# A change to a kernel

A Trainium2 kernel in Tile for eight cores. Each change is traced through the code before it is run; then its result is given, and at the end why.

## The inputs

From the reference program:

~~~python
D_MODEL = 1024
BATCH = 1
SEQ = 1024
DEPTH = 2
CHUNK = 64
N_AB = (DEPTH + 1) // 2
N_C = DEPTH // 2
RMS_EPS = 1e-6
RG_WIDTH = D_MODEL
RG_BLOCKS = 16
RG_BLOCK = RG_WIDTH // RG_BLOCKS
RG_CONV = 4
RG_C = 8.0
HG_HEADS = 8
HG_DK = D_MODEL // HG_HEADS
HG_DV = D_MODEL // HG_HEADS
HG_KW = HG_HEADS * HG_DK
HG_VW = HG_HEADS * HG_DV
AB_SPLITS = (RG_WIDTH, RG_WIDTH, HG_KW, HG_KW, HG_VW, HG_VW)
AB_IN = sum(AB_SPLITS)
AB_OUT = RG_WIDTH + HG_VW
RW_HEAD = 64
RW_HEADS = D_MODEL // RW_HEAD
RW_WIDTH = RW_HEADS * RW_HEAD
RW_DECAY_LORA = 64
RW_AAA_LORA = 64
RW_GN_EPS = 64e-5
kernel_name = "hybrid_rglru_hgrn2_rwkv7_trunk"
_first_inputs = setup_float32
_narrow_inputs = setup_float32
~~~

The reference program's inputs, by name, type and shape, before any split over the cores:

~~~text
x: bfloat16 [1, 1024, 1024]
pre_norm: bfloat16 [2, 1024]
post_norm: bfloat16 [2, 1024]
ab_w_in: bfloat16 [1, 1024, 6144]
ab_w_out: bfloat16 [1, 2048, 1024]
rg_conv_w: bfloat16 [1, 4, 1024]
rg_conv_b: bfloat16 [1, 1024]
rg_w_a: bfloat16 [1, 16, 64, 64]
rg_b_a: bfloat16 [1, 1024]
rg_w_x: bfloat16 [1, 16, 64, 64]
rg_b_x: bfloat16 [1, 1024]
rg_lambda: bfloat16 [1, 1024]
hg_lower_bounds: bfloat16 [3, 1024]
hg_out_norm: bfloat16 [1, 128]
rw_mu: bfloat16 [1, 6, 1024]
rw_w_in: bfloat16 [1, 4, 1024, 1024]
rw_w_out: bfloat16 [1, 1024, 1024]
rw_w0: bfloat16 [1, 1024]
rw_w1: bfloat16 [1, 1024, 64]
rw_w2: bfloat16 [1, 64, 1024]
rw_a0: bfloat16 [1, 1024]
rw_a1: bfloat16 [1, 1024, 64]
rw_a2: bfloat16 [1, 64, 1024]
rw_k_k: bfloat16 [1, 1024]
rw_k_a: bfloat16 [1, 1024]
rw_r_k: bfloat16 [1, 16, 64]
rw_ln_w: bfloat16 [1, 1024]
rw_ln_b: bfloat16 [1, 1024]
~~~

## The kernel

This version passes the check below. Parts that the changes do not touch are left out, as marked.

~~~python
import math
from contextlib import ExitStack
import numpy as np
import concourse.bass as bass
from concourse import mybir
from concourse.libnrt import PhysicalAddress, get_dma_mask_from_physical, logical_to_physical_core_id
CORES = ("core_a", "core_b", "hbm")
BF = mybir.dt.bfloat16
F32 = mybir.dt.float32
AF = mybir.ActivationFunctionType
OP = mybir.AluOpType
AX = mybir.AxisListType
RG = [list(range(8))]
LN_HALF = math.log(0.5)
DECAY = math.exp(-0.5)
def input_shard_spec():
    ch = CORES
    return {
        "x": (None, ch, None),
        "rg_conv_w": (None, None, ch), "rg_conv_b": (None, ch), "rg_b_a": (None, ch),
        "rg_b_x": (None, ch), "rg_lambda": (None, ch), "hg_lower_bounds": (None, ch),
        "rw_w0": (None, ch), "rw_a0": (None, ch), "rw_k_k": (None, ch), "rw_k_a": (None, ch),
        "rw_ln_w": (None, ch), "rw_ln_b": (None, ch), "rg_w_a": (None, ch, None, None),
        "rg_w_x": (None, ch, None, None), "rw_r_k": (None, ch, None),
        "rw_w2": (None, None, ch), "rw_a2": (None, None, ch),
    }
# ... lines 27 to 44 left out
DBG = None
def phys_of(arm, logical):
    return PhysicalAddress.from_phys(logical_to_physical_core_id(logical, arm.node_id_4, trn_type="TRN2"), node_id=arm.node_id_4)
def send_mask(arm, src, dst):
    return get_dma_mask_from_physical(*(logical_to_physical_core_id(c, arm.node_id_4, trn_type="TRN2") for c in (src, dst)))
def kernel(tc, ins, outs):
# ... lines 51 to 62 left out
    with st:
        P = st.enter_context(tc.sbuf_pool(name="persist", bufs=1))
        st.enter_context(stp)
        st.enter_context(stb)
        st.enter_context(st1)
        st.enter_context(st2)
        PS = stp.enter_context(tc.psum_pool(name="ps", bufs=1))
        WB = stb.enter_context(tc.sbuf_pool(name="weights", bufs=1))
        W = st1.enter_context(tc.sbuf_pool(name="work1", bufs=1, side="right"))
        cnt = [0]
        def T(pool, shape, dt, tag, bufs=1):
            cnt[0] += 1
            return pool.tile(shape, dt, name=f"{tag}_{cnt[0]}", tag=tag, bufs=bufs)
        def PJ():
            return T(PS, [128, 2, 512], F32, "pj", 2)
        def MM(dt=F32):
            return T(PS, [128, 512 if dt == F32 else 1024], dt, "mm", 4)
        def FT(n=1024):
            return T(W, [128, n], F32, "F", 5)
        def BT(n=1024):
            return T(W, [128, n], BF, "B", 9)
        def flat(ps):
            return ps[:].rearrange("p h f -> p (h f)")
        def v3(t, j=128):
            return t[:].rearrange("p (c j) -> p c j", j=j)
        def fl(t):
            return t[:].rearrange("p a b -> p (a b)")
        def dump(ap):
            t = T(P, [128, 1024], BF, "dump", 1)
            ve.tensor_copy(out=t[:], in_=ap)
            sy.dma_start(out=outs[0][0, 128 * ndump[0]:128 * ndump[0] + 128, :], in_=t[:])
            ndump[0] += 1
        EX = {n: T(P, [128, 8, 128], BF, "ex_" + n) for n in ("hr", "orr", "hid", "k", "r", "v", "g", "y")}
        EX["halo"] = T(P, [8, 1024], BF, "ex_halo")
        xT = T(WB, [128, 4, 8, 2, 128], BF, "big0")
        stc = ExitStack()
        st.enter_context(stc)
        cc = stc.enter_context(tc.collective(replica_groups=RG, shared_outs=[t[:] for t in EX.values()] + [xT[:]], sems=len(EX) + 4))
        sem_of = dict(zip(EX, cc.sems))
        def exchange(nm, src, **pat):
            dst = EX[nm]
            n = cc.remote_dma_broadcast_einops(dst[:], src, remote_sem=sem_of[nm], **pat)
            cc.wait_inc(sem_of[nm], n, acquire=[dst[:]])
            return dst
        def gather_x(j, src):
            sem = cc.sems[len(EX) + j]
            n = cc.remote_dma_broadcast_einops(xT[:, j], src, remote_sem=sem, repeat="R p k f -> S p R k f")
            cc.wait_inc(sem, n, acquire=[xT[:, j]])
        def a2a(nm, src):
            return exchange(nm, src[:], rearrange="R p S f -> S p R f")
        sync_dep = mybir.DependencyInfo(mybir.DependencyClass.Sync, mybir.DependencyReason.DATA)
        nosync_dep = mybir.DependencyInfo(mybir.DependencyClass.NoSync, mybir.DependencyReason.DATA)
        paced = []
        def paced_load(dst, src, n):
            k = 8 // n
            for q in range(n):
                d = sy.dma_start(out=dst[:, k * q:k * q + k, :], in_=src[:, k * q:k * q + k, :])
                if len(paced) > 1:
                    tc.add_manual_dep(d.ins, paced[-2].ins.name, sync_dep, reason="bounded prefetch")
                paced.append(d)
        x0 = T(P, [128, 1024], BF, "x0")
        sy.dma_start(out=x0[:], in_=ins["x"][0])
        C = T(P, [128, C_END], BF, "C")
# ... lines 126 to 129 left out
        def load_w(s):
            src = ins["ab_w_in"][0][:, bass.ds(pid * 128 + 1024 * s, 128)].rearrange("(k p) n -> p k n", p=128)
            return sy.dma_start(out=wi[:, :, s, :], in_=src)
# ... lines 133 to 139 left out
        def small(c0, n, src, t=spb):
            sy.dma_start(out=t[:, c0:c0 + n], in_=src)
# ... lines 142 to 185 left out
        def load_wr(m, tag):
            wr[m] = T(WB, [128, 8, 1024], BF, tag)
            paced_load(wr[m], ins["rw_w_in"][0, m].rearrange("(k p) d -> p k d", p=128), 4)
# ... lines 189 to 192 left out
        def col(c):
            return sp[:, c:c + 1]
# ... lines 195 to 200 left out
        def D1(c):
            return sc[:, c:c + 1]
# ... lines 203 to 210 left out
        man = ExitStack()
        st.enter_context(man)
        man.enter_context(tc.manual_schedule(engines={mybir.EngineType.Activation}))
        def lnexp():
            ac.preload_act_table_set("natural_log_exp_and_others")
        def silutanh():
            ac.preload_act_table_set("silu_and_others")
# ... lines 218 to 235 left out
        tc.add_manual_dep(late.ins, last.ins.name, sync_dep, reason="x first")
# ... lines 237 to 266 left out
        def proj_part(ps, sec, ks):
            for k in ks:
                for h in range(2):
                    pe.matmul(ps[:, h, :], lhsT=wi[:, k, sec, :], rhs=xT[:, k // 2, 4 * h:4 * h + 4, k % 2, :], start=(k == 0), stop=(k == 7))
        manpe = ExitStack()
        st.enter_context(manpe)
        manpe.enter_context(tc.manual_schedule(engines={mybir.EngineType.PE}))
        ps_f, ps_q = PJ(), PJ()
        proj_part(ps_f, 3, range(0, 2))
# ... lines 276 to 282 left out
        H = [slice(0, 512), slice(512, 1024)]
# ... lines 284 to 301 left out
        def split_exp(Gv, n, j):
            d = FT()
            dv = d[:].rearrange("p (c e j) -> p c e j", e=2, j=j)
            ref = Gv[:, :, 0, j - 1:j].to_broadcast([128, n, j])
            po.tensor_tensor(out=dv[:, :, 0, :], in0=ref, in1=Gv[:, :, 0, :], op=OP.subtract)
            po.tensor_tensor(out=dv[:, :, 1, :], in0=Gv[:, :, 1, :], in1=ref, op=OP.subtract)
            e = BT()
            ac.activation(out=e[:], in_=d[:], func=AF.Exp)
            return e
        def kq(e, j):
            o = BT()
            ov, ev = (t[:].rearrange("p (c e j) -> p c e j", e=2, j=j) for t in (o, e))
            kv, qv = (t[:].rearrange("p (c e j) -> p c e j", e=2, j=j) for t in (k1, qs))
            ve.tensor_tensor(out=ov[:, :, 0, :], in0=ev[:, :, 0, :], in1=kv[:, :, 0, :], op=OP.mult)
            ve.tensor_tensor(out=ov[:, :, 1, :], in0=ev[:, :, 1, :], in1=qv[:, :, 1, :], op=OP.mult)
            return o
# ... lines 318 to 339 left out
        KT = T(W, [128, 8, 128], BF, "KT")
# ... lines 341 to 362 left out
        V = T(W, [128, 8, 128], BF, "V")
# ... lines 364 to 390 left out
        U = T(W, [128, 8, 128], BF, "U")
        for g in range(2):
# ... lines 393 to 397 left out
            for t in ts:
                if t == 0:
                    ve.tensor_copy(out=U[:, 0, :], in_=zs[t])
                else:
                    lastu = ve.scalar_tensor_tensor(out=U[:, t, :], in0=U[:, t - 1, :], scalar=aend[:, t:t + 1], in1=zs[t], op0=OP.mult, op1=OP.add)
        hgm = C[:, C_HG:C_HG + 128].unsqueeze(1).to_broadcast([128, 4, 128])
# ... lines 404 to 417 left out
        tc.add_manual_dep(hsc.ins, lastu.ins.name, nosync_dep, reason="state chain first")
# ... lines 419 to 423 left out
        H = [slice(0, 512), slice(512, 1024)]
# ... lines 425 to 451 left out
        X = st2.enter_context(tc.sbuf_pool(name="work2", bufs=1, reuse_waits="tile", side="right"))
# ... lines 453 to 463 left out
        def F2(n=1024):
            return T(X, [128, n], F32, "F2", 1)
        def B2(n=1024):
            return T(X, [128, n], BF, "B2", 16)
# ... lines 468 to 476 left out
        for h in range(2):
            for k in range(8):
                pe.matmul(pm[h][:], lhsT=hr[:, k, :], rhs=wo[0][:, k, 512 * h:512 * h + 512], start=(k == 0), stop=False)
        for h in range(2):
            for k in range(8):
                pe.matmul(pm[h][:], lhsT=orr[:, k, :], rhs=wo[1][:, k, 512 * h:512 * h + 512], start=False, stop=(k == 7))
        wro = T(P, [128, 8, 1024], BF, "big2")
        paced_load(wro, ins["rw_w_out"][0].rearrange("(k p) d -> p k d", p=128), 4)
        H = [slice(0, 512), slice(512, 1024)]
        def rms2(srcs, c0):
            for h in range(2):
                jk = B2()
                ac.activation(out=jk[:, H[h]], in_=srcs[h], func=AF.Square, accum_out=D1(c0 + h))
            ve.tensor_tensor(out=D1(c0 + 2), in0=D1(c0), in1=D1(c0 + 1), op=OP.add)
            ac.activation(out=D1(c0 + 2), in_=D1(c0 + 2), func=AF.Ln, scale=1.0 / 1024, bias=D1(eps6))
            ac.activation(out=D1(c0 + 2), in_=D1(c0 + 2), func=AF.Exp, scale=-0.5)
            return D1(c0 + 2)
        pmw = F2()
        for h in range(2):
            ve.tensor_tensor(out=pmw[:, H[h]], in0=pm[h][:], in1=rows[:, 0, H[h]], op=OP.mult)
        r1 = rms2([pm[0][:], pm[1][:]], 32)
        x1 = T(P, [128, 1024], F32, "x1")
        x1w = B2()
        u1 = T(X, [128, 1024], BF, "u1")
        for h in range(2):
            ve.scalar_tensor_tensor(out=x1[:, H[h]], in0=pmw[:, H[h]], scalar=r1, in1=x0[:, H[h]], op0=OP.mult, op1=OP.add)
        ve.tensor_tensor(out=x1w[:, H[0]], in0=x1[:, H[0]], in1=rows[:, 1, H[0]], op=OP.mult)
        r2 = rms2([x1[:, H[0]], x1[:, H[1]]], 36)
        po.tensor_tensor(out=x1w[:, H[1]], in0=x1[:, H[1]], in1=rows[:, 1, H[1]], op=OP.mult)
        ve.tensor_scalar(out=u1[:], in0=x1w[:], scalar1=r2, scalar2=None, op0=OP.mult)
        hrow = exchange("halo", u1[127:128, :], repeat="R p f -> S (R p) f")
        pd, pu = [MM(), MM()], [MM(), MM()]
        dmat = C[:, C_D:C_D + 128]
        uT, dT = T(X, [128, 1024], BF, "uT"), T(X, [128, 1024], BF, "dT")
        for rhs, pp, dst, eng in ((dmat, pd, dT, ve), (ident, pu, uT, ac)):
            for h in range(2):
                for k in range(4):
                    pe.matmul(pp[h][:, 128 * k:128 * k + 128], lhsT=u1[:, 512 * h + 128 * k:512 * h + 128 * k + 128], rhs=rhs, start=(k == 0), stop=(k == 3))
                if eng is ac:
                    ac.activation(out=dst[:, H[h]], in_=pp[h][:], func=AF.Copy)
                else:
                    ve.tensor_copy(out=dst[:, H[h]], in_=pp[h][:])
        def mix(m, eng):
            t = B2()
            eng.tensor_tensor(out=t[:], in0=dT[:], in1=mu[:, m].rearrange("p a b -> p (a b)"), op=OP.mult)
            eng.tensor_tensor(out=t[:], in0=t[:], in1=uT[:], op=OP.add)
            c0 = v3(t)[:, :, 0]
            eng.tensor_tensor(out=c0, in0=c0, in1=fix[:, m, :], op=OP.add)
            return t
        silutanh()
        ph = MM()
        for k in range(8):
            pe.matmul(ph[:, 0:128], lhsT=wl[:, k, :], rhs=uT[:, 128 * k:128 * k + 128], start=(k == 0), stop=False)
        for k in range(8):
            pe.matmul(ph[:, 0:128], lhsT=wlm[:, k, :], rhs=dT[:, 128 * k:128 * k + 128], start=False, stop=False)
        phal = MM()
        for k in range(8):
            pe.matmul(phal[:, k:k + 1], lhsT=hrow[:, 128 * k:128 * k + 128], rhs=hal[:], start=True, stop=True)
        hcol = T(X, [128, 8], BF, "hcol")
        fix = T(X, [128, 4, 8], F32, "fix")
        ve.tensor_copy(out=hcol[:], in_=phal[:, 0:8])
        ve.tensor_tensor(out=fix[:], in0=muc[:, 0:4, :], in1=phal[:, 0:8].unsqueeze(1).to_broadcast([128, 4, 8]), op=OP.mult)
        for k in range(8):
            pe.matmul(ph[:, 0:1], lhsT=wlm[:, k, :], rhs=hcol[:, k:k + 1], start=False, stop=(k == 7))
        hid = T(X, [128, 128], BF, "hidt")
        ac.activation(out=hid[0:64, :], in_=ph[0:64, 0:128], func=AF.Tanh)
        ac.activation(out=hid[64:128, :], in_=ph[64:128, 0:128], func=AF.Copy)
        hf = fl(exchange("hid", hid[:], repeat="R p f -> S p R f"))
        mixes = {m: mix(m, ve) for m in (1, 3, 0, 2)}
        def send(nm, src):
            return cc.remote_dma_broadcast_einops(EX[nm][:], src[:], remote_sem=sem_of[nm], rearrange="R p S f -> S p R f")
        def recv(nm, n):
            cc.wait_inc(sem_of[nm], n, acquire=[EX[nm][:]])
            return EX[nm]
        def snd():
            return T(X, [128, 8, 128], BF, "snd", 2)
        def proj_piece(m, pp, s_):
            o = slice(128 * (s_ % 4), 128 * (s_ % 4) + 128)
            for k in range(8):
                pe.matmul(pp[s_ // 4][:, o], lhsT=wr[m][:, k, 128 * s_:128 * s_ + 128], rhs=mixes[m][:, 128 * k:128 * k + 128],
                          start=(k == 0 and s_ % 4 == 0), stop=(k == 7 and s_ % 4 == 3))
        def proj_half(m, pp, h):
            for k in range(8):
                pe.matmul(pp[:], lhsT=mixes[m][:, 128 * k:128 * k + 128], rhs=wr[m][:, k, 512 * h:512 * h + 512], start=(k == 0), stop=(k == 7))
        mandv = ExitStack()
        st.enter_context(mandv)
        mandv.enter_context(tc.manual_schedule(engines={mybir.EngineType.DVE}))
        pj = PJ()
        pk = [pj[:, 0, :], pj[:, 1, :]]
        sk = snd()
        for s_ in range(6):
            proj_piece(1, pk, s_)
        ac.activation(out=fl(sk)[:, H[0]], in_=pk[0], func=AF.Copy)
        thz = T(X, [128, 8, 129], F32, "thz")
        po.memset(thz[:, :, 0:1], 0.0)
        tha = B2()
        for h in range(2):
            pz = MM()
            pe.matmul(pz[:], lhsT=w2[0:64, :], rhs=hf[0:64, H[h]], start=True, stop=True)
            ac.activation(out=thz[:, 4 * h:4 * h + 4, 1:129], in_=pz[:].rearrange("p (c t) -> p c t", t=128), func=AF.Tanh, scale=0.5, bias=D1(14))
        pas = [MM(), MM()]
        for h in range(2):
            pe.matmul(pas[h][:], lhsT=w2[64:128, :], rhs=hf[64:128, H[h]], start=True, stop=True)
        for s_ in range(6, 8):
            proj_piece(1, pk, s_)
        ac.activation(out=fl(sk)[:, H[1]], in_=pk[1], func=AF.Copy)
        nk = send("k", sk)
        for h in range(2):
            ac.activation(out=tha[:, H[h]], in_=pas[h][:], func=AF.Tanh, scale=0.5, bias=D1(15))
        lnexp()
        Rc = T(X, [128, 8, 129], F32, "Rc")
        ac2 = T(X, [128, 2, 8], F32, "ac2")
        alr = T(X, [128, 8], F32, "alr")
        kp, hb, ksq, rn, kk = B2(), B2(), B2(), F2(), B2()
        def dscan(h):
            t4 = slice(4 * h, 4 * h + 4)
            ve.tensor_scalar(out=thz[:, t4, 1:129], in0=thz[:, t4, 1:129], scalar1=1.0, scalar2=None, op0=OP.add)
            ve.tensor_tensor_scan(out=fl(Rc)[:, 516 * h:516 * h + 516], data0=rm129[:, 516 * h:516 * h + 516],
                                  data1=fl(thz)[:, 516 * h:516 * h + 516], initial=0.0, op0=OP.mult, op1=OP.add)
        def dcentre(h):
            t4 = slice(4 * h, 4 * h + 4)
            ve.tensor_copy(out=ac2[:, 0, t4], in_=Rc[:, t4, 64])
            ve.tensor_tensor(out=Rc[:, t4], in0=Rc[:, t4], in1=ac2[:, 0, t4].unsqueeze(2).to_broadcast([128, 4, 129]), op=OP.subtract)
        dscan(0)
        dcentre(0)
        ve.tensor_scalar(out=kp[:], in0=tha[:], scalar1=D1(16), scalar2=D1(17), op0=OP.mult, op1=OP.add)
        dscan(1)
        ve.tensor_scalar(out=hb[:], in0=tha[:], scalar1=0.5, scalar2=0.5, op0=OP.mult, op1=OP.add)
        sg = snd()
        pg = [MM(), MM()]
        for h in range(2):
            proj_half(3, pg[h], h)
        rck = recv("k", nk)
        kr = fl(rck)
        for h in range(2):
            ve.tensor_tensor(out=ksq[:, H[h]], in0=kr[:, H[h]], in1=kr[:, H[h]], op=OP.mult)
            po.tensor_tensor(out=kp[:, H[h]], in0=kp[:, H[h]], in1=kr[:, H[h]], op=OP.mult)
        dcentre(1)
        pns = [MM(), MM()]
        for h in range(2):
            pe.matmul(pns[h][:], lhsT=blkk[:], rhs=ksq[:, H[h]], start=True, stop=True)
            ve.tensor_scalar(out=rn[:, H[h]], in0=pns[h][:], scalar1=1e-24, scalar2=None, op0=OP.max)
        EA, ER, EI = B2(), B2(), B2()
        def ei(h):
            t4 = slice(4 * h, 4 * h + 4)
            ac.activation(out=v3(EI)[:, t4], in_=Rc[:, t4, 1:129], func=AF.Exp, scale=0.5 * DECAY)
        def ea(h):
            t4 = slice(4 * h, 4 * h + 4)
            ac.activation(out=v3(EA)[:, t4], in_=Rc[:, t4, 0:128], func=AF.Exp, scale=-0.5 * DECAY)
        def rnorm(h):
            ac.activation(out=rn[:, H[h]], in_=rn[:, H[h]], func=AF.Ln, scale=1e9)
            ac.activation(out=rn[:, H[h]], in_=rn[:, H[h]], func=AF.Exp, scale=-0.5, bias=D1(lnhk))
        ac.activation(out=fl(sg)[:, H[0]], in_=pg[0][:], func=AF.Copy)
        ei(0)
        ea(0)
        ac.activation(out=fl(sg)[:, H[1]], in_=pg[1][:], func=AF.Copy)
        ng = send("g", sg)
        rnorm(0)
        rnorm(1)
        ei(1)
        ea(1)
        ac.activation(out=v3(ER), in_=Rc[:, :, 1:129], func=AF.Exp, scale=-0.5 * DECAY)
        SC = T(WB, [128, 8, 2, 4, 128], BF, "big0")
        BB = T(WB, [128, 8192], BF, "big1")
        AR = BB[:, 0:2048].rearrange("p (t a j) -> p t a j", t=8, a=2)
        Bt, Kt, BtT, KtT, vt = (BB[:, 2048 + 1024 * i:3072 + 1024 * i].rearrange("p (t j) -> p t j", t=8) for i in range(5))
        yg = BB[:, 7168:8192]
        for h in range(2):
            t4 = slice(4 * h, 4 * h + 4)
            po.tensor_tensor(out=Kt[:, t4], in0=v3(kp)[:, t4], in1=v3(EI)[:, t4], op=OP.mult)
        for h in range(2):
            t4 = slice(4 * h, 4 * h + 4)
            ve.tensor_tensor(out=hb[:, H[h]], in0=hb[:, H[h]], in1=EI[:, H[h]], op=OP.mult)
            ve.scalar_tensor_tensor(out=kk[:, H[h]], in0=kr[:, H[h]], scalar=col(S_KK), in1=rn[:, H[h]], op0=OP.mult, op1=OP.mult)
            ve.tensor_tensor(out=AR[:, t4, 0, :], in0=v3(kk)[:, t4], in1=v3(EA)[:, t4], op=OP.mult)
            ve.tensor_tensor(out=Bt[:, t4], in0=v3(hb)[:, t4], in1=v3(kk)[:, t4], op=OP.mult)
        mandv.close()
        ve.tensor_tensor(out=ac2[:, 1, 0:7], in0=Rc[:, 0:7, 128], in1=ac2[:, 0, 1:8], op=OP.add)
        ac.activation(out=alr[:, 0:7], in_=ac2[:, 1, 0:7], func=AF.Exp, scale=-0.5 * DECAY)
        manpe.close()
        man.close()
        stp.close()
        PS = st.enter_context(tc.psum_pool(name="ps2", bufs=1, reuse_waits="tile"))
        def M1(dt=F32):
            return T(PS, [128, 512 if dt == F32 else 1024], dt, "m", 6)
        def MW():
            return T(PS, [128, 512], F32, "w", 2)
        def g16(ap):
            return ap.rearrange("p (c j) -> p c j", j=64)
        load = [0.0, 0.0]
        def evac(dst, src, n=512):
            cd, ca = 0.06 + 0.00105 * n, 0.04 + 0.00086 * n
            i = 0 if load[0] + cd <= load[1] + ca else 1
            load[i] += (cd, ca)[i]
            if i == 0:
                ve.tensor_copy(out=dst, in_=src)
            else:
                ac.copy(out=dst, in_=src)
        manpe2 = ExitStack()
        st.enter_context(manpe2)
        pass
        m_first = [M1()]
        NN = T(WB, [128, 16, 2, 2, 128], BF, "big3")
        nfree = list(range(16))
        XX = T(X, [128, 4, 8, 128], BF, "mu")
        mA = C[:, C_MA:C_MA + 128].unsqueeze(1).unsqueeze(1).to_broadcast([128, 2, 2, 128])
        mR = C[:, C_MR:C_MR + 128].unsqueeze(1).unsqueeze(1).to_broadcast([128, 2, 2, 128])
        AtN = C[:, C_NEG:C_NEG + 128]
        got = {}
        def rproj(s_):
            if s_ == 0:
                got["pr"] = [MW(), MW()]
            proj_piece(0, got["pr"], s_)
        def rsend():
            sr = snd()
            for h in range(2):
                evac(fl(sr)[:, H[h]], got["pr"][h][:])
            got["nr"] = send("r", sr)
            recv("g", ng)
        def vproj(h):
            if h == 0:
                got["sv"] = snd()
            pp = MW()
            proj_half(2, pp, h)
            evac(fl(got["sv"])[:, H[h]], pp[:])
            if h == 1:
                got["nv"] = send("v", got["sv"])
                recv("r", got["nr"])
                for h in range(2):
                    t4 = slice(4 * h, 4 * h + 4)
                    ve.tensor_tensor(out=AR[:, t4, 1, :], in0=EX["r"][:, t4], in1=v3(ER)[:, t4], op=OP.mult)
                    load[0] += 0.34
        def vcentre():
            recv("v", got["nv"])
            vr = fl(EX["v"])
            vm = T(X, [128, 16], F32, "vm")
            ve.tensor_reduce(out=vm[:], in_=g16(vr), axis=AX.X, op=OP.add)
            ve.tensor_scalar(out=vm[:], in0=vm[:], scalar1=1.0 / 64, scalar2=None, op0=OP.mult)
            ve.tensor_tensor(out=g16(BB[:, 6144:7168]), in0=g16(vr), in1=vm[:].unsqueeze(2).to_broadcast([128, 16, 64]), op=OP.subtract)
            load[0] += 2.5
        def transposed(src, dst):
            p_ = M1(BF)
            for t in range(8):
                pe.transpose(p_[:, 128 * t:128 * t + 128], src[:, t, :], ident)
            evac(dst, p_[:].rearrange("p (t j) -> p t j", t=8), 1024)
        def scores(g, b):
            ps_ = [m_first.pop() if m_first else M1(), M1()]
            for a_ in range(2):
                t = 2 * g + a_
                for lhs, o in ((Bt, 0), (Kt, 128)):
                    for h in range(2):
                        hp = slice(64 * h, 64 * h + 64)
                        pe.matmul(ps_[h][:, 256 * a_ + o:256 * a_ + o + 128], lhsT=lhs[hp, t, :], rhs=AR[hp, t, b, :], start=True, stop=True)
            for h in range(2):
                pv = ps_[h][:].rearrange("p (t a j) -> p t a j", t=2, a=2)
                so = SC[:, 2 * g:2 * g + 2, h].rearrange("p t (a b) j -> p t a b j", b=2)[:, :, :, b, :]
                if b == 0:
                    ve.tensor_tensor(out=so, in0=pv, in1=mA, op=OP.mult)
                    load[0] += 0.6
                else:
                    evac(so, pv)
                    po.tensor_tensor(out=so, in0=so, in1=mR, op=OP.mult)
        def scoresA(g):
            scores(g, 0)
        def scoresR(g):
            scores(g, 1)
        def quad(ap):
            return ap.rearrange("p (q j) -> p q j", j=128)
        def xt(g):
            px = M1(BF)
            for a_ in range(2):
                for h in range(2):
                    o = 256 * a_ + 128 * h
                    pe.transpose(px[:, o:o + 128], SC[:, 2 * g + a_, h, 0, :], ident)
            evac(XX[:, g, 0:4, :], quad(px[:, 0:512]))
        FF = []
        WW = []
        def rhs0(g):
            if not WW:
                WW.append(T(WB, [128, 8192], BF, "big5"))
            p_ = M1()
            for a_ in range(2):
                t = 2 * g + a_
                pe.matmul(p_[:, 256 * a_:256 * a_ + 128], lhsT=AR[:, t, 0, :], rhs=AtN, start=True, stop=True)
                for h in range(2):
                    pe.matmul(p_[:, 256 * a_ + 128 + 64 * h:256 * a_ + 192 + 64 * h], lhsT=SC[:, t, h, 2, :], rhs=vt[:, t, 64 * h:64 * h + 64],
                              start=True, stop=True)
            evac(WW[0][:, 512 * g:512 * g + 512], p_[:])
        Nc = {(g, 0): [[SC[:, 2 * g + a_, h, 0, :] for h in range(2)] for a_ in range(2)] for g in range(4)}
        nslot = {}
        def power(g, lev):
            last = lev == 5
            nr = 64 if last else 128
            c0 = 128 - nr
            sl = nslot[g, lev + 1] = nfree.pop(0)
            pn_ = M1()
            for a_ in range(2):
                for h in range(2):
                    o = 256 * a_ + 128 * h
                    pe.matmul(pn_[0:nr, o + c0:o + 128], lhsT=XX[:, g, 2 * a_ + h, 0:nr], rhs=Nc[g, lev][a_][h][:, c0:128], start=True, stop=True)
            if lev < 5:
                px = M1()
                xc = 64 if lev == 4 else 128
                for a_ in range(2):
                    for h in range(2):
                        o = 256 * a_ + 128 * h
                        pe.matmul(px[:, o:o + xc], lhsT=Nc[g, lev][a_][h], rhs=XX[:, g, 2 * a_ + h, 0:xc], start=True, stop=True)
            nd = NN[:, sl].rearrange("p a b c -> p (a b) c")
            evac(nd[0:nr, :, c0:128], quad(pn_[:])[0:nr, :, c0:128], 4 * nr)
            if lev < 5:
                evac(XX[:, g, 0:4, 0:xc], quad(px[:])[:, :, 0:xc], 4 * xc)
            Nc[g, lev + 1] = [[NN[:, sl, a_, h, :] for h in range(2)] for a_ in range(2)]
        def apply(g, lev):
            last = lev == 6
            W4 = WW[0][:, 512 * g:512 * g + 512].rearrange("p (a b h k) -> p a b h k", a=2, b=2, h=2)
            pw = M1()
            pwv = pw[:].rearrange("p (a b h k) -> p a b h k", a=2, b=2, h=2)
            on_act = not last and load[0] + 0.62 > load[1] + 0.52
            for a_ in range(2):
                for h in range(2):
                    if last:
                        pe.matmul(pwv[64:128, a_, :, h, :], lhsT=Nc[g, 6][a_][h][0:64, 64:128], rhs=W4[0:64, a_, :, h, :], start=True, stop=True,
                                  tile_position=(0, 64))
                    else:
                        pe.matmul(pwv[:, a_, :, h, :], lhsT=Nc[g, lev][a_][h], rhs=W4[:, a_, :, h, :], start=True, stop=not on_act)
                        if on_act:
                            pe.matmul(pwv[:, a_, :, h, :], lhsT=ident, rhs=W4[:, a_, :, h, :], start=False, stop=True)
            lo = 64 if last else 0
            wv = WW[0][lo:128, 512 * g:512 * g + 512]
            if on_act:
                ac.copy(out=wv, in_=pw[lo:128, :])
                load[1] += 0.48
            else:
                ve.tensor_tensor(out=wv, in0=pw[lo:128, :], in1=wv, op=OP.add)
                load[0] += 0.6
            if lev > 0:
                nfree.append(nslot[g, lev])
        blk = C[:, C_BLK:C_BLK + 128]
        gst = T(X, [128, 16], F32, "gst")
        py = {}
        G = {}
        def setup():
            F4 = T(WB, [128, 4096], F32, "big4")
            G["Ps"] = F4[:, 0:1024].rearrange("p (t j) -> p t j", t=8)
            G["Wg"], G["Bg"] = F4[:, 1024:2048], F4[:, 2048:3072]
            G["q"] = [F4[:, 3072 + 256 * i:3328 + 256 * i] for i in range(4)]
            G["Ph"], G["RT"], G["St"], G["ysn"] = (WW[0][:, 2048 + 1024 * i:3072 + 1024 * i].rearrange("p (t j) -> p t j", t=8) for i in range(4))
            po.memset(G["St"][:, 0, :], 0.0)
        def wpart(t, b, h=None):
            w = WW[0][:, 512 * (t // 2) + 256 * (t % 2) + 128 * b:512 * (t // 2) + 256 * (t % 2) + 128 * b + 128]
            return w if h is None else w[:, 64 * h:64 * h + 64]
        def maps(t):
            if t < 7:
                p_ = M1()
                pe.matmul(p_[:, 0:128], lhsT=wpart(t, 0), rhs=BtT[:, t, :], start=True, stop=False)
                pe.matmul(p_[:, 0:128], lhsT=ident, rhs=ident, start=False, stop=True)
                pe.matmul(p_[:, 128:256], lhsT=BtT[:, t, :], rhs=wpart(t, 1), start=True, stop=False)
                pe.matmul(p_[:, 128:256], lhsT=KtT[:, t, :], rhs=vt[:, t, :], start=False, stop=True)
                ve.tensor_tensor(out=G["Ph"][:, t, :], in0=p_[:, 0:128], in1=blk, op=OP.mult)
                ve.scalar_tensor_tensor(out=G["Ps"][:, t, :], in0=p_[:, 128:256], scalar=alr[:, t:t + 1], in1=blk, op0=OP.mult, op1=OP.mult)
                load[0] += 0.45
            pr = M1()
            pe.matmul(pr[:, 0:128], lhsT=ident, rhs=AR[:, t, 1, :], start=True, stop=False)
            for h in range(2):
                pe.matmul(pr[64 * h:64 * h + 64, 0:128], lhsT=wpart(t, 0, h), rhs=SC[:, t, h, 1, :], start=False, stop=True,
                          tile_position=(0, 64 * h))
            evac(G["RT"][:, t, :], pr[:, 0:128], 128)
        def readout_local(t):
            if t % 2 == 0:
                py[t // 2] = MW()
            for h in range(2):
                oh = py[t // 2][:, 128 * (t % 2) + 64 * h:128 * (t % 2) + 64 * h + 64]
                pe.matmul(oh, lhsT=SC[:, t, h, 1, :], rhs=wpart(t, 1, h), start=(t % 2 == 0 and h == 0), stop=False)
                pe.matmul(oh, lhsT=SC[:, t, h, 3, :], rhs=vt[:, t, 64 * h:64 * h + 64], start=False, stop=False)
        def chain(t):
            if t < 7:
                p2 = M1()
                pe.matmul(p2[:, 0:128], lhsT=G["Ph"][:, t, :], rhs=G["St"][:, t, :], start=True, stop=True)
                ve.scalar_tensor_tensor(out=G["St"][:, t + 1, :], in0=p2[:, 0:128], scalar=alr[:, t:t + 1], in1=G["Ps"][:, t, :], op0=OP.mult, op1=OP.add)
                load[0] += 0.25
        def readout_state(t):
            pe.matmul(py[t // 2][:, 128 * (t % 2):128 * (t % 2) + 128], lhsT=G["RT"][:, t, :], rhs=G["St"][:, t, :], start=False, stop=(t % 2 == 1))
        def gate_silu():
            gc, sig, ex = B2(), B2(), F2()
            ve.tensor_scalar(out=gc[:], in0=fl(EX["g"]), scalar1=-40.0, scalar2=None, op0=OP.max)
            ac.activation(out=ex[:], in_=gc[:], func=AF.Exp, scale=-1.0)
            ac.activation(out=ex[:], in_=ex[:], func=AF.Ln, bias=D1(one_c))
            ac.activation(out=sig[:], in_=ex[:], func=AF.Exp, scale=-1.0)
            po.tensor_tensor(out=sig[:], in0=sig[:], in1=gc[:], op=OP.mult)
            G["gate"] = sig
            load[0] += 0.34
            load[1] += 2.85
        def bonus():
            rkr = B2()
            po.tensor_tensor(out=rkr[:], in0=kp[:], in1=fl(EX["r"]), op=OP.mult)
            hsr = T(X, [128, 2], BF, "hsr")
            po.tensor_tensor(out=hsr[:], in0=C[:, C_HS:C_HS + 2], in1=col(S_RK).to_broadcast([128, 2]), op=OP.mult)
            G["rkr"], G["hsr"] = rkr, hsr
        def gate_terms():
            rkr, hsr = G["rkr"], G["hsr"]
            pb = M1()
            for t in range(8):
                pe.matmul(pb[:, 2 * t:2 * t + 2], lhsT=rkr[:, 128 * t:128 * t + 128], rhs=hsr[:], start=True, stop=True)
            bon = T(X, [128, 16], F32, "bon")
            ve.tensor_copy(out=bon[:], in_=pb[:, 0:16])
            Wg, Bg, gr = G["Wg"], G["Bg"], G["gate"]
            po.tensor_tensor(out=quad(Wg), in0=v3(gr), in1=lnrows[:, 0, :].unsqueeze(1).to_broadcast([128, 8, 128]), op=OP.mult)
            po.tensor_tensor(out=g16(Bg), in0=g16(fl(EX["v"])), in1=bon[:].unsqueeze(2).to_broadcast([128, 16, 64]), op=OP.mult)
            po.tensor_tensor(out=quad(Bg), in0=quad(Bg), in1=lnrows[:, 1, :].unsqueeze(1).to_broadcast([128, 8, 128]), op=OP.add)
            po.tensor_tensor(out=Bg, in0=Bg, in1=gr[:], op=OP.mult)
        def norm(g):
            s4, cs = slice(4 * g, 4 * g + 4), slice(256 * g, 256 * g + 256)
            ysq, yw = G["q"][g % 2], G["q"][2 + g % 2]
            ac.activation(out=ysq, in_=py[g][:, 0:256], func=AF.Square)
            ve.tensor_tensor(out=yw, in0=py[g][:, 0:256], in1=G["Wg"][:, cs], op=OP.mult)
            ve.tensor_reduce(out=gst[:, s4], in_=g16(ysq), axis=AX.X, op=OP.add)
            ac.activation(out=gst[:, s4], in_=gst[:, s4], func=AF.Ln, scale=1.0 / 64, bias=D1(gneps))
            ac.activation(out=gst[:, s4], in_=gst[:, s4], func=AF.Exp, scale=-0.5)
            ve.tensor_tensor(out=g16(yw), in0=g16(yw), in1=gst[:, s4].unsqueeze(2).to_broadcast([128, 4, 64]), op=OP.mult)
            ve.tensor_tensor(out=yg[:, cs], in0=yw, in1=G["Bg"][:, cs], op=OP.add)
            load[0] += 1.4
            load[1] += 0.7
        def send_prep(g):
            pt_ = M1(BF)
            for t_ in range(2):
                pe.transpose(pt_[:, 128 * t_:128 * t_ + 128], yg[:, 256 * g + 128 * t_:256 * g + 128 * t_ + 128], ident)
            ac.activation(out=G["ysn"][:, 2 * g:2 * g + 2, :], in_=pt_[:, 0:256].rearrange("p (t j) -> p t j", t=2), func=AF.Copy)
        todo = [(-30 + s_, rproj, (s_,)) for s_ in range(8)]
        todo += [(-22, rsend, ()), (-12, scoresA, (0,)), (-11.5, scoresA, (1,)), (-11, vproj, (0,)), (-10.5, xt, (0,)), (-10.2, xt, (1,)),
                 (-10, vproj, (1,)), (-9.5, scoresA, (2,)), (-8.8, scoresA, (3,)), (-8.5, xt, (2,)), (-7.9, xt, (3,)),
                 (-0.5, gate_silu, ()), (-5.1, scoresR, (0,)), (-4.1, scoresR, (1,)), (-7.3, vcentre, ()), (-2.8, bonus, ()),
                 (-5.6, rhs0, (0,)), (-5.5, rhs0, (1,)), (-3.9, setup, ()), (-1.8, transposed, (Bt, BtT)), (-0.8, transposed, (Kt, KtT)),
                 (0.3, scoresR, (2,)), (1.2, scoresR, (3,)), (-3.3, rhs0, (2,)), (-3.2, rhs0, (3,)), (2.2, gate_terms, ())]
        for lev in range(6):
            todo += [(-9.2 + lev, power, (0, lev)), (-9 + lev, power, (1, lev))]
            todo += [(-5.3 + lev, power, (2, lev)), (-5.25 + lev, power, (3, lev))]
        for lev in range(7):
            todo += [(-5.0 + lev, apply, (0, lev)), (-4.95 + lev, apply, (1, lev)), (-2.6 + lev, apply, (2, lev)), (-2.5 + lev, apply, (3, lev))]
        for t in range(4):
            todo += [(2.2 + 0.2 * t, maps, (t,)), (2.3 + 0.2 * t, readout_local, (t,)), (3.2 + 0.5 * t, chain, (t,)), (3.6 + 0.5 * t, readout_state, (t,))]
        for t in range(4, 8):
            todo += [(4.6 + 0.2 * (t - 4), maps, (t,)), (4.65 + 0.2 * (t - 4), readout_local, (t,)), (5.2 + 0.5 * (t - 4), chain, (t,)), (5.6 + 0.5 * (t - 4), readout_state, (t,))]
        todo += [(4.61, norm, (0,)), (5.61, norm, (1,)), (5.7, send_prep, (0,)), (6.5, send_prep, (1,)), (6.3, norm, (2,)), (7.3, norm, (3,)),
                 (8.5, send_prep, (2,)), (9.5, send_prep, (3,))]
        for _, fn, arg in sorted(todo, key=lambda e: e[0]):
            fn(*arg)
        ysn = G["ysn"]
        vr = fl(EX["v"])
        manpe2.close()
        yrc = a2a("y", ysn)
        stc.close()
        wu2 = M1()
        for _ in range(8):
            pe.matmul(wu2[:], lhsT=ident, rhs=ysn[:, 4:8, :], start=True, stop=True)
        pf = [M1(), M1()]
        for h in range(2):
            for k in range(8):
                pe.matmul(pf[h][:], lhsT=yrc[:, k, :], rhs=wro[:, k, 512 * h:512 * h + 512], start=(k == 0), stop=(k == 7))
        pfw, ob = F2(), T(P, [128, 1024], BF, "ob")
        for h in range(2):
            ve.tensor_tensor(out=pfw[:, H[h]], in0=pf[h][:], in1=rows[:, 2, H[h]], op=OP.mult)
        r3 = rms2([pf[0][:], pf[1][:]], 40)
        Q = [slice(256 * q, 256 * q + 256) for q in range(4)]
        for q in range(4):
            ve.scalar_tensor_tensor(out=ob[:, Q[q]], in0=pfw[:, Q[q]], scalar=r3, in1=x1[:, Q[q]], op0=OP.mult, op1=OP.add)
        if DBG == 2:
            dump(x1[:])
            dump(yg)
            dump(ob[:])
            dump(kr)
            dump(kk[:])
            dump(kp[:])
            return
        allot = T(WB, [128, 4, 8, 256], BF, "big0")
        allo = [allot[:, q] for q in range(4)]
        with tc.collective(replica_groups=RG, shared_outs=[allot[:]], sems=4) as cg:
            for arm in tc.SwitchCoreId([mybir.EngineType.Pool]):
                root = arm.logical - arm.logical % 8
                if arm.logical == root:
                    cg.wait_entry_barrier(synchronizes=[allot[:]])
                    n = sum(send_mask(arm, root + r, root).bit_count() for r in range(1, 8))
                    for q in range(4):
                        cg.wait_inc(cg.sems[q], n, acquire=[allo[q]])
                else:
                    dst = phys_of(arm, root)
                    for q in range(4):
                        cg.remote_dma(allo[q][:, arm.logical % 8, :], ob[:, Q[q]], remote_sem=cg.sems[q], pid=dst.pnc, routing_id=dst.rid,
                                      dma_engine_mask=send_mask(arm, arm.logical, root))
        with tc.If(pid == 0):
            osrc = outs[0][0].rearrange("(r p) d -> p r d", p=128)
            sy.dma_start(out=osrc[:, 0, :], in_=ob[:])
            for q in range(4):
                (ac, sy)[q % 2].dma_start(out=osrc[:, 1:8, Q[q]], in_=allo[q][:, 1:8, :])
~~~

## The check

Each version is built for the chip and then run in the instruction-level simulator with its race detector on. The run must end, and the outputs must be finite and agree with the reference within bounds. A version can fail by a data race, a semaphore race, a deadlock, NaN or inf, wrong values, a read of memory that it has not written, or a refusal by the build. The simulator fills memory that was never written with NaN and refuses most reads of bytes that still belong to an earlier tile. Tile gives a tile its slot at its first write; tiles of one tag take their slots in the order in which the code first writes them, while other ready work may be reordered; a deadlock over slots is found when the kernel is built.

## Change 1, to the kernel above

~~~diff
--- before.py
+++ after.py
@@ -674,7 +674,7 @@
                 ac.copy(out=dst, in_=src)
         manpe2 = ExitStack()
         st.enter_context(manpe2)
-        pass
+        manpe2.enter_context(tc.manual_schedule(engines={mybir.EngineType.PE, mybir.EngineType.DVE}))
         m_first = [M1()]
         NN = T(WB, [128, 16, 2, 2, 128], BF, "big3")
         nfree = list(range(16))
@@ -915,7 +915,7 @@
         for t in range(4):
             todo += [(2.2 + 0.2 * t, maps, (t,)), (2.3 + 0.2 * t, readout_local, (t,)), (3.2 + 0.5 * t, chain, (t,)), (3.6 + 0.5 * t, readout_state, (t,))]
         for t in range(4, 8):
-            todo += [(4.6 + 0.2 * (t - 4), maps, (t,)), (4.65 + 0.2 * (t - 4), readout_local, (t,)), (5.2 + 0.5 * (t - 4), chain, (t,)), (5.6 + 0.5 * (t - 4), readout_state, (t,))]
+            todo += [(4.6 + 0.2 * (t - 4), maps, (t,)), (4.9 + 0.02 * (t - 4) + (0.92 if t > 5 else 0), readout_local, (t,)), (5.2 + 0.5 * (t - 4), chain, (t,)), (5.6 + 0.5 * (t - 4), readout_state, (t,))]
         todo += [(4.61, norm, (0,)), (5.61, norm, (1,)), (5.7, send_prep, (0,)), (6.5, send_prep, (1,)), (6.3, norm, (2,)), (7.3, norm, (3,)),
                  (8.5, send_prep, (2,)), (9.5, send_prep, (3,))]
         for _, fn, arg in sorted(todo, key=lambda e: e[0]):
~~~

### Trace

1. Hunks, in order.
   - Hunk 1: `pass` becomes `manpe2.enter_context(tc.manual_schedule(engines={PE, DVE}))`. TensorE and VectorE issue in code order from there to `manpe2.close()`. No buffer, shape or index changes.
   - Hunk 2: the sort keys of `readout_local(4..7)` go from 4.65, 4.85, 5.05, 5.25 to 4.90, 4.92, 5.86, 5.88. This touches PSUM tag "w" (2 slots), where `py[2]` and `py[3]` are created.

2. Hunk 1, context nesting. `mandv.close()`, `manpe.close()` and `man.close()` all run before this line, so no manual schedule is open on either engine. `manpe2.close()` already follows the loop, before `a2a("y", ysn)`. ScalarE and GpSimd stay free. The scope is well formed.

3. Can a fixed PE and DVE order deadlock on tag "w"? First writes in key order:
   - `got["pr"]` takes two slots at -30, read by the evacs of `rsend` at -22.
   - `vproj` at -11 and -10 takes one slot each, evacuated in the same call.
   - `py[0]` comes at 2.3 and `py[1]` at 2.7 (t=2).
   - `py[2]` comes at 4.90 and needs the slot of `py[0]`. Its last readers are the Square and the `Wg` multiply of `norm(0)` at 4.61, after `readout_state(0)` at 3.6 and `readout_state(1)` at 4.1.
   - `py[3]` comes at 5.86 and needs `py[1]`, read by `norm(1)` at 5.61, after `readout_state(2)` at 4.6 and `readout_state(3)` at 5.1.

   Every release stands earlier in code than the reuse. At the old key 5.05, `py[3]` would have stood ahead of `norm(1)`, and in-order PE would have held back `readout_state(3)` at 5.1. The second hunk removes exactly that cycle.

4. Is `py` written before it is used under the new keys? `readout_state(4)` is at 5.6 and `readout_state(5)` at 6.1, after the local parts at 4.90 and 4.92; `norm(2)` is at 6.3. `readout_state(6)` is at 6.6 and `readout_state(7)` at 7.1, after 5.86 and 5.88; `norm(3)` is at 7.3. No KeyError arises and every read follows its sums.

5. Accumulation flags in the `py` banks. `start=(t % 2 == 0 and h == 0)` is true once per bank, at t=4 and t=6. As the Trainium skill states in its PSUM page, that clears the bits of the whole bank on the written quadrants, and later matmuls overwrite clear columns and add to set ones. Local 4 precedes local 5, and both precede states 4 and 5. The other half of the bank is not cleared midway, so the sums hold.

6. Operands of the moved matmuls. `SC[:, t, h, 1, :]` and index 3 come from `scoresR(2)` at 0.3 and `scoresR(3)` at 1.2. `wpart(t, 1, h)` is final after `apply(2,6)` at 3.4 and `apply(3,6)` at 3.5. `vt` comes from `vcentre` at -7.3. `WW[0]` columns 0..2047 do not meet `Ph`, `RT`, `St` or `ysn`, which start at 2048. All are written earlier.

7. Tag "m", six slots, under strict order. `scores` holds two tiles, `power` two, `apply` one, `maps` two, and each is read by an evacuation or VectorE op in the same function. `m_first` is consumed by the first `scores` call. A seventh tile therefore waits only on earlier code. ScalarE copies take no slot of this tag. No cycle.

8. Does strict DVE order block on data produced later?
   - First trip: the `AR[:, t4, 1, :]` products in `vproj(1)` wait for "r", sent in `rsend` at -22.
   - Middle: `gc` at -0.5 reads "g", sent before the region. `gate_terms` at 2.2 is listed before `maps(0)`, and the stable sort keeps that. Its `rkr` is from `bonus` at -2.8.
   - Last: `norm(3)` needs `chain(6)` at 6.2 and `maps(7)` at 5.2.

   `vcentre` waits for "v", sent at -10. Across cores the order is the same and each wait follows its send.

9. Do other results shift? `readout_local` never touches `load`, `nfree` or `nslot`, so each `evac` and `on_act` choice stays as it was. `NN` slots return in `apply(g, lev)`, after `power(g, lev)` read them (-9.2+lev against -5+lev for g=0; -5.3+lev against -2.6+lev for g=2).

10. Could a fixed order drop a wait? Manual scheduling fixes order while Tile still derives the semaphores. The `py` bank hand-over from ScalarE and VectorE to TensorE remains a tracked slot release, so no PSUM collision appears.

11. Weighing. The riskiest new access is the first write of `py[3]` at 5.86 into the slot of `py[1]`; `(5.61, norm, (1,))` closes it, with a margin of 0.25 in key. No fault was found in slots, sums or waits. The forecast is that the version passes, the residual risk lying in how the builder handles fixed DVE order beside freely scheduled ScalarE and GpSimd.

Verdict before the run: it passes the check (chance of passing: 88 in 100).

### Result

The version passed the check.

## Why change 1 passed

A near version deadlocked:

~~~text
concourse.bass_interp.DeadlockException: Deadlock detected!
Tile w_306_1944 (needed by I-1945, InstMatmult from kernel.py::849) is waiting for a slot of tag 'w' of pool 'ps2' (bufs=2); all of that tag's slots are held by w_290_1844, w_300_1908.
If the tiles on a line above must be live at the same time, raise bufs= for their tag or give some of them another tag.
Core 0, ins I-1946, InstMatmult from kernel.py::850 deadlocked waiting for instruction I-1945, InstMatmult from kernel.py::849 to start in instruction I-1946
Core 0, ins I-1947, InstMatmult from kernel.py::849 deadlocked waiting for instruction I-1946, InstMatmult from kernel.py::850 to start in instruction I-1947
[cut]
~~~

From that version to this one:

~~~diff
--- before.py
+++ after.py
@@ -916,5 +916,5 @@
             todo += [(2.2 + 0.2 * t, maps, (t,)), (2.3 + 0.2 * t, readout_local, (t,)), (3.2 + 0.5 * t, chain, (t,)), (3.6 + 0.5 * t, readout_state, (t,))]
         for t in range(4, 8):
-            todo += [(4.6 + 0.2 * (t - 4), maps, (t,)), (4.65 + 0.2 * (t - 4), readout_local, (t,)), (5.2 + 0.5 * (t - 4), chain, (t,)), (5.6 + 0.5 * (t - 4), readout_state, (t,))]
+            todo += [(4.6 + 0.2 * (t - 4), maps, (t,)), (4.9 + 0.02 * (t - 4) + (0.92 if t > 5 else 0), readout_local, (t,)), (5.2 + 0.5 * (t - 4), chain, (t,)), (5.6 + 0.5 * (t - 4), readout_state, (t,))]
         todo += [(4.61, norm, (0,)), (5.61, norm, (1,)), (5.7, send_prep, (0,)), (6.5, send_prep, (1,)), (6.3, norm, (2,)), (7.3, norm, (3,)),
                  (8.5, send_prep, (2,)), (9.5, send_prep, (3,))]
~~~

Change 1 fixes TensorE and VectorE to code order, so a slot of tag "w" (`MW()`, 2 slots) is sure to come back if its last users stand earlier in code than the tile that reuses it; a TensorE user that stands later is held behind the matmul that waits for the slot. The tightest place is `py[3]`, created by `readout_local(6)`. It reuses the slot of `py[1]`, which `readout_state(3)` still writes at 5.1 and `norm(1)` reads at 5.61. The new key, 4.9 + 0.04 + 0.92 = 5.86, puts it after both.

The near version had the same fixed order but the old key, 4.65 + 0.4 = 5.05. TensorE met `readout_local(6)` before `readout_state(3)`. The refused tile `w_306` counts out as `py[3]`: nine "m" tiles separate `py[1]` from `py[2]` (`w_290` to `w_300`), and five separate `py[2]` from `py[3]` (`w_300` to `w_306`). So `py[1]` and `py[2]` held both slots, and the release of `py[1]` needed a matmul queued behind the blocked one.

The old keys passed in the kernel before change 1 because TensorE's order was free there: `readout_state(3)` could go ahead of the waiting matmul.

The message and the code give the rule: a reuse must follow, on an in-order engine, the work of that engine that frees its slot. Such a deadlock is found in building, so nothing reaches a chip.

The trace in hindsight. The forecast was right. Step 3 decided it: it listed the eight tiles of tag "w" (two of `got["pr"]`, two of `vproj`, four of `py`), derived the cycle at the old key 5.05 (`readout_state(3)` at 5.1 held back) and showed 5.86 clear of 5.61. The near version's run confirms that cycle, tile for tile.

One detail of step 3 is false and changes nothing: `got["pr"]` does not take both slots at -30, since a tile gets its slot at its first write and the second tile is first written by `rproj(4)` at -26. In step 7, "`power` two" and "`maps` two" are peaks: `power(g, 5)` and `maps(7)` take one tile each, which only eases the count.

Step 10 leans on a general reading of Tile, that manual order keeps the derived semaphores, since the builder's code is not printed. The pass settles that doubt, and the closing one about fixed VectorE order beside free ScalarE and GpSimd, for the build and the simulator, not for a chip.

To carry over. When a change puts an engine into code order, list the first writes of each scarce PSUM tag by sort key and check that every last writer and reader of the tile being replaced that is on that engine, or that depends on work queued there behind the reuse, comes before the reuse; an order that only free scheduling made workable can then deadlock.
